# A change to a kernel

A Trainium2 kernel in raw Bass. Each change is traced through the code before it is run; then its result is given, and at the end why.

## The inputs

From the reference program:

~~~python
D_MODEL = 1024
BATCH = 1
SEQ = 1024
DEPTH = 2
GRID_W = 64
CTX_LEN = 256
D_MIX = 2 * D_MODEL
SSD_HEADS = 16
SSD_HEAD_DIM = 64
SSD_WIDTH = SSD_HEADS * SSD_HEAD_DIM
SSD_GROUPS = 4
SSD_HPG = SSD_HEADS // SSD_GROUPS
SSD_STATE = 128
SSD_GN = SSD_GROUPS * SSD_STATE
SSD_XBC = SSD_WIDTH + 2 * SSD_GN
SSD_DT = 2 * SSD_HEADS
SSD_CHUNK = 128
SHORT_CONV = 3
DIFF_HEADS = 4
DIFF_DIM = 64
DIFF_WIDTH = DIFF_HEADS * 2 * DIFF_DIM
DIFF_SCALE = DIFF_DIM ** -0.5
Q_BLOCK = 128
ROPE_BASE = 10000.0
ROPE_FREQS = DIFF_DIM // 4
HY_WIDTH = D_MIX - SSD_WIDTH - DIFF_WIDTH
HY_ORDER = 2
HY_BANDS = 16
HY_EMB = 1 + 2 * HY_BANDS
HY_HIDDEN = 64
HY_DECAY_FAST = 0.3
HY_DECAY_SLOW = 1.5
HY_DECAY_TARGET = 1e-2
HY_MIN_DECAY = math.log(HY_DECAY_TARGET) / HY_DECAY_SLOW
HY_MAX_DECAY = math.log(HY_DECAY_TARGET) / HY_DECAY_FAST
IN_SIZES = (SSD_WIDTH, SSD_XBC, SSD_DT, DIFF_WIDTH, DIFF_WIDTH, DIFF_WIDTH, DIFF_WIDTH, 3 * HY_WIDTH, HY_WIDTH)
N_IN = sum(IN_SIZES)
~~~

The reference program's inputs, by name, type and shape:

~~~text
x: float32 [1, 1024, 1024]
c: float32 [1, 1024]
ctx: float32 [1, 256, 1024]
c_ctx: float32 [1024]
w_ada: float32 [2, 1024, 3072]
b_ada: float32 [2, 3072]
w_in: float32 [2, 1024, 7200]
ssd_conv_w: float32 [2, 3, 2048]
ssd_conv_b: float32 [2, 2048]
ssd_dt_bias: float32 [2, 2, 16]
ssd_a_log: float32 [2, 2, 16]
ssd_d: float32 [2, 16]
ssd_norm_w: float32 [2, 1024]
diff_lambda: float32 [2, 4, 64]
hy_conv_w: float32 [2, 3, 1536]
hy_conv_b: float32 [2, 1536]
hy_w1: float32 [2, 33, 64]
hy_b1: float32 [2, 64]
hy_w2: float32 [2, 64, 64]
hy_b2: float32 [2, 64]
hy_w3: float32 [2, 64, 2048]
hy_b3: float32 [2, 2048]
hy_freq: float32 [2, 64]
hy_bias: float32 [2, 2, 512]
w_out: float32 [2, 2048, 1024]
ln_g: float32 [2, 1024]
ln_b: float32 [2, 1024]
~~~

## The kernel

This version passes the check below. Parts that the changes do not touch are left out, as marked.

~~~python
import math
from contextlib import ExitStack, contextmanager
import numpy as np
import concourse.bass as bass
from concourse import mybir
F32 = mybir.dt.float32
F32R = mybir.dt.float32r
ACT = mybir.ActivationFunctionType
ALU = mybir.AluOpType
AX = mybir.AxisListType
P = 128
D = 1024
# ... lines 13 to 23 left out
ORDER = 2
# ... lines 25 to 113 left out
def stage(nc, *names):
    with ExitStack() as ctx:
        sems = [ctx.enter_context(nc.semaphore(n)) for n in names]
        yield ctx, sems
        nums = sorted(s.num for s in sems)
# ... lines 119 to 124 left out
def sb(nc, ctx, name, shape, dtype=F32):
    return ctx.enter_context(nc.sbuf_tensor(name, list(shape), dtype))
def ps(nc, ctx, name, cols):
    return ctx.enter_context(nc.psum_tensor(name, [P, cols], F32))
# ... lines 129 to 131 left out
def norm_stage(nc, tag, u_hi, u_lo, ident, src_lat, src_ctx, c, c_ctx, w_ada, b_ada, mod_dram):
    NCH = 3 * D // GW
    with stage(nc, tag + "c_in", tag + "wada0", tag + "wada1", tag + "bada", tag + "cond_ready",
               tag + "mod_mm", tag + "mod_ready", tag + "modT_mm", tag + "modT_ready",
               tag + "h_in_ctx", tag + "h_in_lat0", tag + "h_in_lat1", tag + "var_ready", tag + "std_ready", tag + "xn_ready",
               tag + "xT_ready", tag + "hi_ready", tag + "u_ready", tag + "lo_ready", tag + "dve_step", tag + "stored") as (ctx, sems):
        (c_in, wada0, wada1, bada, cond_ready, mod_mm, mod_ready, modT_mm, modT_ready, h_in_ctx, h_in_lat0, h_in_lat1, var_ready,
         std_ready, xn_ready, xT_ready, hi_ready, u_ready, lo_ready, dve_step, stored) = sems
# ... lines 140 to 153 left out
        with nc.Block() as block:
            @block.sync
            def _(sp):
                with nc.allow_non_contiguous_dma(reason="two vectors onto the partitions"):
                    sp.dma_start(cond[:, :, 0], c_ctx.rearrange("(k p) -> p k", p=P)).then_inc(c_in, 16)
                    sp.dma_start(cond[:, :, 1], c[0].rearrange("(k p) -> p k", p=P)).then_inc(c_in, 16)
                sp.dma_start(xn[:, 0:CT], src_ctx.rearrange("(t p) n -> p t n", p=P)).then_inc(h_in_ctx, 16)
                for half, h_in in enumerate((h_in_lat0, h_in_lat1)):
                    t = 4 * half
                    sp.dma_start(xn[:, CT + t:CT + t + 4], src_lat[t * P:(t + 4) * P].rearrange("(t p) n -> p t n", p=P)).then_inc(h_in, 16)
                sp.dma_start(ba[:, :], b_ada.partition_broadcast(2)).then_inc(bada, 16)
                for j in range(NCH):
                    if j >= 2:
                        sp.wait_ge(mod_mm, j - 1)
                    sp.dma_start(wa[:, j % 2], w_ada[:, j * GW:(j + 1) * GW].rearrange("(k p) n -> p k n", p=P)).then_inc(wada[j % 2], 16)
                sp.wait_ge(mod_ready, NCH)
                sp.dma_start(mod_dram, mod[:, 2 * D:3 * D]).then_inc(stored, 16)
                sp.wait_ge(stored, 16)
            @block.scalar
            def _(act):
                act.wait_ge(c_in, 32)
                act.activation(cond[:], cond[:], ACT.Silu).then_inc(cond_ready, 1)
                for t in range(TT):
                    act.wait_ge(var_ready, t + 1)
                    act.activation(mv[:, t, 2:3], mv[:, t, 1:2], ACT.Sqrt).then_inc(std_ready, 1)
                act.wait_ge(modT_ready, 1)
                n = 0
                for b in batches:
                    for k in range(KD):
                        act.wait_ge(xT_ready, n + 1)
                        w = len(b) * P
                        scale = modT[:, KD + k, (b[0] >= CT):(b[0] >= CT) + 1]
                        shift = modT[:, k, (b[0] >= CT):(b[0] >= CT) + 1]
                        x = px[:, (n % 4) * BANK:(n % 4) * BANK + w]
                        act.activation(u_hi[:, k, b[0] * P:b[0] * P + w], x, ACT.Identity, scale=scale, bias=shift).then_inc(hi_ready, 1)
                        if n >= 4:
                            act.wait_ge(lo_ready, n - 3)
                        act.activation(u[:, n % 4, 0:w], x, ACT.Identity, scale=scale, bias=shift).then_inc(u_ready, 1)
                        n += 1
            @block.vector
            def _(dve):
# ... lines 195 to 230 left out
            @block.tensor
            def _(pe):
                pe.wait_ge(cond_ready, 1)
                for j in range(NCH):
                    pe.wait_ge(wada[j % 2], 16 * (j // 2 + 1))
                    if j >= 2:
                        pe.wait_ge(mod_ready, j - 1)
                    for k in range(KD):
                        mm = pe.matmul(pm[0:2, (j % 2) * BANK:(j % 2 + 1) * BANK], cond[:, k], wa[:, j % 2, k], start=(k == 0), stop=(k == KD - 1))
                    mm.then_inc(mod_mm, 1)
                pe.wait_ge(mod_ready, NCH)
                for k in range(2 * KD):
                    mm = pe.transpose(pT[:, 2 * k:2 * k + 2], mod[:, k * P:(k + 1) * P], ident[0:2, 0:2])
                mm.then_inc(modT_mm, 1)
                n = 0
                for b in batches:
                    pe.wait_ge(xn_ready, b[-1] + 1)
                    for k in range(KD):
                        if n >= 4:
                            pe.wait_ge(u_ready, n - 3)
                        for i, t in enumerate(b):
                            mm = pe.transpose(px[:, (n % 4) * BANK + i * P:(n % 4) * BANK + (i + 1) * P], xn[:, t, k * P:(k + 1) * P], ident[:, :])
                        mm.then_inc(xT_ready, 1)
                        n += 1
def filter_work(chunks, pieces):
# ... lines 256 to 267 left out
    for c, (J, o, q, tok) in enumerate(chunks + [(0, 0, 0, 0)]):
# ... lines 269 to 271 left out
        for s in range(max(J, J_prev) // 2):
            if s < J // 2:
                put("PE", "E", c, s, 0.9, ("ACT", "S", 1, pieces - 1), ("DVE", "W", 0, 0), *([("DVE", "E", c, s - 1)] if s else []))
                put("DVE", "E", c, s, 1.5 if s == 0 else 0.8, ("PE", "E", c, s), ("SP", "DEC", c - o, 0))
                put("ACT", "Q", c, s, 0.7, ("DVE", "E", c, s))
                put("POOL", "A", c, s, 1.6, ("ACT", "Q", c, s))
# ... lines 278 to 286 left out
        if J:
            put("PE", "N", c, 0, 0.5, ("POOL", "A", c, J // 2 - 1))
            put("ACT", "RS", c, 0, 3.4, ("PE", "N", c, 0))
            for lvl, cost in enumerate((4.9, 5.4, 3.3, 2.5, 1.7) if J == 8 else (1.6,)):
                put("DVE", "B", c, lvl, cost, *([("SP", "ST", prev, 0)] if c else []))
    return work, needs
POINTS = 4
def weave(tiles, n_rope, chunks, pieces):
    work, needs = filter_work(chunks, pieces)
    slots = {e: [[] for _ in range(len(tiles) + 1)] for e in work}
    slots["PE"] = [[[] for _ in range(POINTS)] for _ in range(len(tiles) + 1)]
# ... lines 298 to 324 left out
    for m, (on_pe, on_dve, on_act) in enumerate(tiles):
        for p in range(POINTS):
# ... lines 327 to 331 left out
            for _ in range(2):
# ... lines 333 to 348 left out
def project_stage(nc, tag, u_hi, u_lo, w_in, runs, convs, swap_d, cos_d, sin_d, tri, feat_d, decay_d, filters, w1_d, b1_d, w2_d, b2_d, w3_d, b3_d, freq_d, bias_d):
    CW = P
    n_taps = sum(bias.shape[0] // P for _, bias in convs)
# ... lines 352 to 368 left out
    with stage(nc, tag + "w0_in", tag + "w1_in", tag + "tables_in", tag + "w_rounded", tag + "w_split", tag + "pad_ready", tag + "acc_ready", tag + "acc_free",
               tag + "swapped", tag + "conv_step", tag + "finished", tag + "silu_done", tag + "ctx_copied", tag + "qk_rounded", tag + "qk_split",
               tag + "stored0", tag + "stored1", tag + "mlp_in", tag + "w3_in", tag + "mat_in", tag + "dec_in", tag + "bias_in", tag + "mlp_mm", tag + "mlp_step", tag + "sin_done",
               tag + "w_step", tag + "e_mm", tag + "e_ready", tag + "fixed", tag + "squared", tag + "sq_added", tag + "norm_mm", tag + "norm_step", tag + "dft_step", tag + "r_ready",
               tag + "k_mm", tag + "k_read", tag + "skip_added", tag + "k_step", tag + "k_stored") as (ctx, sems):
        (w0_in, w1_in, tables_in, w_rounded, w_split, pad_ready, acc_ready, acc_free, swapped, conv_step, finished, silu_done, ctx_copied, qk_rounded, qk_split,
         stored0, stored1, mlp_in, w3_in, mat_in, dec_in, bias_in, mlp_mm, mlp_step, sin_done, w_step, e_mm, e_ready, fixed, squared, sq_added, norm_mm, norm_step, dft_step, r_ready,
         k_mm, k_read, skip_added, k_step, k_stored) = sems
# ... lines 377 to 395 left out
        R = sb(nc, ctx, tag + "R", [P, 8, 2, 2 * CW])
        Tm = sb(nc, ctx, tag + "Tm", [P, 16, 2 * CW])
# ... lines 398 to 404 left out
        spare = R[:].rearrange("p j a n -> p (j a n)")
# ... lines 406 to 412 left out
        with nc.Block() as block:
            @block.sync
            def _(sp):
                def filter_load(kind, a):
# ... lines 417 to 430 left out
                    elif kind == "BI":
                        J, o, q, tok = chunks[a]
                        sp.wait_ge(r_ready, a + 1)
# ... lines 434 to 467 left out
            @block.gpsimd
            def _(pool):
                def filter_sum(c, s):
                    J, o, q, tok = chunks[c]
                    x = turns_before[c] + s
                    if x == 0:
                        pool.wait_ge(stored0, 16 * (n_rope // 2))
                        pool.wait_ge(stored1, 16 * (n_rope // 2))
                    pool.wait_ge(squared, x + 1)
                    if s == 0:
                        if c:
                            pool.wait_ge(norm_mm, c)
                        pool.tensor_tensor(sum_sq, sq[:, 0:2 * CW], sq[:, 2 * CW:4 * CW], ALU.add).then_inc(sq_added, 2)
                    else:
                        for half in range(2):
                            pool.wait_ge(sq_added, 2 * x + half)
                            pool.tensor_tensor(sum_sq, sum_sq, sq[:, half * 2 * CW:(half + 1) * 2 * CW], ALU.add).then_inc(sq_added, 1)
                pool.wait_ge(pad_ready, 1)
                for m in range(NT):
                    for item, c, s in slots["POOL"][m]:
                        filter_sum(c, s)
                    pool.wait_ge(w_in_sem[m % 2], 16 * (m // 2 + 1))
                    if m >= 2:
                        pool.wait_ge(acc_ready, m - 1)
                    pool.tensor_tensor(w_hi[:, m % 2], wt[:, m % 2], zero[:].unsqueeze(2).to_broadcast([P, KD, P]), ALU.add).then_inc(w_rounded, 1)
                    pool.wait_ge(w_rounded, m + 1)
                    pool.tensor_tensor(w_lo[:, m % 2], wt[:, m % 2], w_hi[:, m % 2], ALU.subtract).then_inc(w_split, 1)
                for item, c, s in slots["POOL"][NT]:
                    filter_sum(c, s)
            @block.tensor
            def _(pe):
# ... lines 499 to 534 left out
                def spectra(c, s):
                    J, o, q, tok = chunks[c]
                    x = turns_before[c] + s
                    if s == 0:
                        pe.wait_ge(mat_in, 16 * (1 + (J != chunks[0][0])))
                        pe.wait_ge(norm_step, 2 * c + 1)
                        pe.wait_ge(r_ready, c + 1)
                    else:
                        pe.wait_ge(k_read, x)
                    for kk in range(2):
                        k = 2 * s + kk
                        for e in range(2):
                            out, cols = S1[:, (2 * kk + e) * CW:(2 * kk + e + 1) * CW], slice(e * CW, (e + 1) * CW)
                            if e and k == 0:
                                pe.matmul(out, mats[:, 4 * J], R[:, 0, 0, cols], start=True, stop=False)
                                pe.matmul(out, mats[:, 4 * J + 1], R[:, 0, 0, 0:CW], start=False, stop=False)
                            else:
                                pe.matmul(out, mats[:, 4 * k + 2 * e], R[:, k, 0, cols], start=True, stop=False)
                            mm = pe.matmul(out, mats[:, 4 * k + 2 * e + 1], R[:, k, 1, cols], start=False, stop=True)
# ... lines 554 to 589 left out
            @block.scalar
            def _(act):
# ... lines 592 to 611 left out
                def filter_act(kind, a, b):
                    if kind == "S":
                        sine(a, b)
                    elif kind == "Q":
# ... lines 616 to 658 left out
            @block.vector
            def _(dve):
                do = Steps(dve, dft_step)
                levels = {}
# ... lines 663 to 702 left out
                def transform(c, lvl):
                    J, o, q, tok = chunks[c]
                    if lvl == 0:
# ... lines 706 to 712 left out
                        levels[c] = butterfly_levels(do, J, eo[:], R, Tm)
                    next(levels[c])
                    if lvl == (4 if J == 8 else 0):
                        dve.sem_inc(r_ready, 1)
# ... lines 717 to 785 left out
def v_dt_stage(nc, tag, u_hi, u_lo, w_in, tri, ident, dt_bias, a_log, v_d, las_d, small):
    to_end, whole, grow = (small[:, i] for i in range(3))
    H2 = 2 * HEADS
    with stage(nc, tag + "wv_in", tag + "wdt_in", tag + "wdt_split", tag + "wv_rounded", tag + "wv_split", tag + "vec_in", tag + "v_mm", tag + "v_copied", tag + "v_out", tag + "dt_mm", tag + "dt_copied", tag + "dtT_mm",
               tag + "dve_step", tag + "act_step", tag + "la_mm", tag + "la_ready", tag + "laT_mm", tag + "laT_ready", tag + "ldt_step", tag + "la_out") as (ctx, sems):
        wv_in, wdt_in, wdt_split, wv_rounded, wv_split, vec_in, v_mm, v_copied, v_out, dt_mm, dt_copied, dtT_mm, dve_step, act_step, la_mm, la_ready, laT_mm, laT_ready, ldt_step, la_out = sems
# ... lines 792 to 812 left out
        flat = "p t h -> p (t h)"
        lam = pl[:, 0:N].rearrange("p (t h) -> p t h", h=H2)
        end = pl[:, BANK:BANK + N].rearrange("p (t h) -> p t h", h=H2)
        with nc.Block() as block:
            @block.sync
            def _(sp):
                with nc.allow_non_contiguous_dma(reason="128 columns of w_in"):
                    sp.dma_start(wdt[:], w_in[:, DT0:DT0 + P].rearrange("(k p) n -> p k n", p=P)).then_inc(wdt_in, 16)
                sp.dma_start(bias[:], dt_bias.rearrange("a h -> (a h)").partition_broadcast(P)).then_inc(vec_in, 16)
                sp.dma_start(alog[:], a_log.rearrange("a h -> (a h)").partition_broadcast(P)).then_inc(vec_in, 16)
                sp.dma_start(wv[:], w_in[:, V0:V0 + HYW].rearrange("(k p) n -> p k n", p=P)).then_inc(wv_in, 16)
                sp.wait_ge(laT_ready, 3)
                sp.dma_start(las_d.rearrange("a h t -> h a t"), laS[:].bitcast(F32)).then_inc(la_out, 16)
                sp.wait_ge(la_out, 16)
            @block.tensor
            def _(pe):
# ... lines 829 to 858 left out
            @block.gpsimd
            def _(pool):
                pool.wait_ge(wv_in, 16)
                for k in range(0, KD):
                    pool.tensor_copy(wv_s[0][:, k], wv[:, k]).then_inc(wv_rounded, 1)
                    pool.wait_ge(wv_rounded, k + 1)
                    pool.tensor_tensor(wv_s[1][:, k], wv[:, k], wv_s[0][:, k], ALU.subtract).then_inc(wv_split, 1)
            @block.scalar
            def _(act):
                act.wait_ge(vec_in, 32)
                act.activation(alog[:], alog[:], ACT.Exp).then_inc(act_step, 1)
                act.wait_ge(dve_step, 2)
                act.activation(tmp[:, 1], tmp[:, 1], ACT.Exp, scale=-1.0).then_inc(act_step, 1)
                act.wait_ge(act_step, 2)
                act.activation(tmp[:, 1], tmp[:, 1], ACT.Ln, bias=1.0).then_inc(act_step, 1)
                act.wait_ge(ldt_step, 1)
                act.activation(ldt[:].rearrange(flat), ldt[:].rearrange(flat), ACT.Ln).then_inc(ldt_step, 1)
                for t in range(TT):
                    act.wait_ge(v_mm, t + 1)
                    act.activation(vb[:, t], pv[:, (t % 2) * BANK:(t % 2 + 1) * BANK], ACT.Copy).then_inc(v_copied, 1)
                    act.wait_ge(v_copied, t + 1)
                    act.dma_start(v_d[t * P:(t + 1) * P], vb[:, t]).then_inc(v_out, 16)
                act.wait_ge(dve_step, 8)
                act.activation(to_end.rearrange(flat), to_end.rearrange(flat), ACT.Exp).then_inc(act_step, 1)
                act.activation(whole.rearrange(flat), pl[:, BANK:BANK + N], ACT.Exp).then_inc(act_step, 1)
                act.activation(grow, la, ACT.Exp)
                act.wait_ge(v_out, 16 * TT)
            @block.vector
            def _(dve):
# ... lines 888 to 904 left out
                dve.tensor_tensor(dt.rearrange(flat), tmp[:, 1], tmp[:, 2], ALU.add).then_inc(dve_step, 1)
# ... lines 906 to 909 left out
                dve.tensor_scalar(ldt[:].rearrange(flat), dt.rearrange(flat), 1e-37, None, ALU.max).then_inc(ldt_step, 1)
# ... lines 911 to 923 left out
                dve.tensor_tensor(to_end.rearrange(flat), to_end.rearrange(flat), dt.rearrange(flat), ALU.mult).then_inc(dve_step, 1)
R2 = math.sqrt(0.5)
C1, C3 = math.cos(math.pi / 8), math.cos(3 * math.pi / 8)
class Steps:
    def __init__(self, engine, sem):
        self.engine, self.sem, self.n = engine, sem, 0
    def add(self, out, a, b):
        self.engine.tensor_tensor(out, a, b, ALU.add).then_inc(self.sem, 1)
        self.n += 1
    def sub(self, out, a, b):
        self.engine.tensor_tensor(out, a, b, ALU.subtract).then_inc(self.sem, 1)
        self.n += 1
    def scale(self, out, a, s):
        self.engine.tensor_scalar(out, a, s, None, ALU.mult).then_inc(self.sem, 1)
        self.n += 1
    def axpy(self, out, s, a, b, op=ALU.add):
        self.engine.scalar_tensor_tensor(out, a, s, b, ALU.mult, op).then_inc(self.sem, 1)
# ... lines 941 to 947 stand in the diff
        return R[:, k, 1]
    if J == 2:
        do.add(r(0), u[:, 0], u[:, 1])
        do.sub(w(0), u[:, 0], u[:, 1])
        do.scale(R[:, 1], u[:, 0:2], 1.0)
        do.level()
        yield
        return
# ... lines 956 to 964 stand in the diff
    do.sub(r(4), s[:, 0], s[:, 2])
    do.sub(w(4), s[:, 1], s[:, 3])
    do.add(Tm[:, 14:16], s[:, 0:2], s[:, 2:4])
    do.sub(r(2), d[:, 1], d[:, 3])
    do.add(w(2), d[:, 1], d[:, 3])
    do.axpy(r(1), R2, a2, u[:, 0])
    do.axpy(r(3), -R2, a2, u[:, 0])
    do.axpy(w(1), R2, b2, u[:, 4])
# ... lines 973 to 977 left out
    do.level()
    yield
    do.add(r(0), Tm[:, 14], Tm[:, 15])
    do.sub(w(0), Tm[:, 14], Tm[:, 15])
# ... lines 982 to 987 left out
    do.level()
# ... lines 989 to 991 left out
    do.sub(r(7), r(1), Tm[:, 10])
    do.sub(r(5), r(3), Tm[:, 9])
    do.sub(w(7), Tm[:, 12], w(1))
    do.sub(w(5), Tm[:, 13], w(3))
    do.level()
    yield
    do.add(r(1), r(1), Tm[:, 10])
    do.add(r(3), r(3), Tm[:, 9])
    do.add(w(1), Tm[:, 12], w(1))
    do.add(w(3), Tm[:, 13], w(3))
    do.level()
    yield
# ... lines 1004 to 1010 stand in the diff
        return Q[:, k, 1]
    def t(i):
        return Tm[:, i]
    if J == 2:
        do.add(t(0), q(0), v(0))
        do.sub(t(1), q(0), v(0))
        do.level()
        yield
        do.add(y[:, 0:2], Tm[:, 0:2], Q[:, 1])
        do.level()
        yield
        return
    for at, k in ((0, 1), (4, 3), (10, 2)):
        do.add(Tm[:, at:at + 2], Q[:, k], Q[:, 8 - k])
        do.sub(Tm[:, at + 2:at + 4], Q[:, k], Q[:, 8 - k])
    do.add(t(8), q(0), v(0))
    do.sub(t(9), q(0), v(0))
    do.level()
    yield
    do.add(Q[:, 0], Tm[:, 8:10], Q[:, 4])
    do.sub(Q[:, 1], Tm[:, 8:10], Q[:, 4])
    do.scale(t(14), t(12), R2)
    do.add(q(2), t(0), t(4))
    do.sub(v(2), t(3), t(7))
    do.sub(q(3), t(0), t(4))
# ... lines 1036 to 1040 left out
    do.level()
# ... lines 1042 to 1049 left out
    do.sub(y[:, 4], q(0), t(10))
    do.add(y[:, 2], q(1), t(13))
    do.sub(y[:, 6], q(1), t(13))
    do.add(t(0), q(3), v(3))
    do.sub(t(4), v(3), q(3))
    do.level()
    yield
    do.add(t(1), q(7), t(15))
    do.sub(t(2), t(15), q(7))
    do.add(t(3), v(7), t(5))
    do.sub(t(6), t(5), v(7))
    do.add(y[:, 1], v(0), t(8))
    do.sub(y[:, 5], v(0), t(8))
    do.add(y[:, 3], v(1), t(9))
    do.sub(y[:, 7], v(1), t(9))
    do.add(y[:, 0], y[:, 0], q(2))
    do.add(y[:, 4], y[:, 4], v(2))
    do.axpy(y[:, 2], R2, t(0), y[:, 2])
# ... lines 1068 to 1078 stand in the diff
        pass
TURN_IN = {0: (1,), 1: (2, 3), 2: (4,), 3: (5,), 4: (6,), 5: (7,), 6: (8,), 7: (9,), 8: (10,), 9: (11,), 10: (12,), 11: (13,), 12: (14,), 13: (15,)}
FIRST_STEP = 3
def matrix_block(k, i):
    return i if k == 0 else 4 + 3 * (k - 1) + (0, 1, 1, 2)[i]
def attention_hyena_stage(nc, tag, layer, first_tile, ident, lam_vecs, qk_d, v_d, gate_d, hp_d, kf_d, fwd_d, inv_d, o_d):
    tiles = list(range(first_tile, TT))
    nq = len(tiles)
    t0 = first_tile * P
    units = [(h, q) for h in range(AH) for q in tiles]
    NU = len(units)
    J = LAT // P
    phases = [(c, o) for pair in (0, 2) for o in range(ORDER) for c in (pair, pair + 1)]
    NS = 4 * len(phases)
    rows_in = [(x, c, half) for x, c in ((0, 0), (0, 1), (1, 0), (1, 1), (0, 2), (1, 2), (0, 3), (1, 3)) for half in range(2)]
    NI = max(NU + 4, FIRST_STEP + NS + 2)
    def keys(q):
        return CTX if q < CT else T
# ... lines 1097 to 1102 stand in the diff
    before = [sum(batches[:n]) for n in range(NU + 1)]
    with stage(nc, tag + "lam_in", tag + "s00_in", tag + "s01_in", tag + "s10_in", tag + "s11_in", tag + "v0_in", tag + "v1_in",
               tag + "lam_step", tag + "lam_exp", tag + "scored", tag + "maxed", tag + "exped", tag + "mix_step", tag + "mixed", tag + "turned",
               tag + "turned_copied", tag + "pv_done", tag + "squared", tag + "log_done", tag + "rms_ready", tag + "scaled", tag + "o_turned",
# ... lines 1107 to 1117 stand in the diff
        q_s = sb(nc, ctx, tag + "q", [P, 2, 2, T], F32R)
        k_hi = sb(nc, ctx, tag + "k_hi", [P, 2, 2, T], F32R)
        k_lo = sb(nc, ctx, tag + "k_lo", [P, 2, 2, T], F32R)
        g_s = sb(nc, ctx, tag + "g", [P, 2, T])
        v_s = sb(nc, ctx, tag + "v", [P, 2, TT, P])
        prob = sb(nc, ctx, tag + "prob", [P, 3, T])
        mix = sb(nc, ctx, tag + "mix", [P, 2, T])
        mixT = sb(nc, ctx, tag + "mixT", [P, TT, P])
# ... lines 1126 to 1141 left out
        R = sb(nc, ctx, tag + "R", [P, 2, J, 2, P])
        Tm = sb(nc, ctx, tag + "Tm", [P, 16, P])
# ... lines 1144 to 1152 left out
        def flat(buf, c):
            return buf[:, c].rearrange("p j n -> p (j n)")
        with nc.Block() as block:
            @block.sync
            def _(sp):
# ... lines 1158 to 1175 left out
                def load_spectra(n):
                    p, s = divmod(n, 4)
                    c, o = phases[p]
                    if n >= 2:
                        sp.wait_ge(y_ready, n - 1)
                    sp.dma_start(K[:, n % 2], kf_d[o][:, 4 * s:4 * s + 4, P * c:P * (c + 1)]).then_inc(k_in[n % 2], 16)
                    if s == 0:
                        sp.dma_start(kn[:], kf_d[o][:, 2 * J, P * c:P * (c + 1)]).then_inc(kn_in, 16)
                sp.dma_start(flat(u, 0), chunk_rows(0)).then_inc(u_in[0], 16)
                sp.dma_start(lv[:], lam_vecs.partition_broadcast(P)).then_inc(lam_in, 16)
                load(0)
                sp.dma_start(fwd[:], fwd_d).then_inc(mats_in, 16)
                sp.dma_start(flat(u, 1), chunk_rows(1)).then_inc(u_in[1], 16)
                for n in range(2):
                    load_spectra(n)
                sp.dma_start(inv[:], inv_d).then_inc(mats_in, 16)
                for c in range(2):
                    sp.dma_start(flat(x, c), chunk_rows(4 + c)).then_inc(x_in[c], 16)
                load(1)
                for c in range(2, 4):
                    sp.dma_start(flat(u, c), chunk_rows(c)).then_inc(u_in[c], 16)
                    sp.dma_start(flat(x, c), chunk_rows(4 + c)).then_inc(x_in[c], 16)
                for i in range(NI):
# ... lines 1199 to 1202 left out
                    if back_at >= 0 and back_at % 4 == 0 and back_at // 4 < len(phases):
                        p = back_at // 4
                        c, o = phases[p]
                        if o == 0:
                            sp.wait_ge(z_step, c + 1)
                            sp.dma_start(flat(x, c), chunk_rows(8 + c)).then_inc(x_in[c], 16)
                        else:
                            sp.wait_ge(out_ready, c + 1)
                            sp.dma_start(o_d[1536 + P * c:1536 + P * (c + 1), CTX:T], flat(u, c)).then_inc(hy_stored, 16)
# ... lines 1212 to 1218 left out
                sp.wait_ge(hy_stored, 64)
            @block.tensor
            def _(pe):
# ... lines 1222 to 1236 left out
                def turn(n, b, with_out):
                    h, q = units[n]
                    if b == 0:
                        pe.wait_ge(mixed, n + 1)
                        pe.wait_ge(rows_copied, rows_before(n + 2))
# ... lines 1242 to 1264 left out
                def turn_rows(n):
                    which, c, half = rows_in[n]
                    if half == 0:
                        pe.wait_ge((u_in, x_in)[which][c], 16)
                    if n:
                        pe.wait_ge(rows_copied, n)
                    for j in range(4 * half, 4 * half + 4):
                        mm = pe.transpose(pT[:, (j % 4) * P:(j % 4 + 1) * P], (u, x)[which][:, c, j], ident[:, :])
                    mm.then_inc(rows_turned, 1)
                def forward(n):
                    p, s = divmod(n, 4)
                    f = phases[p][0] % 2
                    if n == 0:
                        pe.wait_ge(mats_in, 32)
                    if s == 0:
                        pe.wait_ge(r_ready, p + 1)
                    if n:
                        pe.wait_ge(q_copied, n)
                    for k in (2 * s, 2 * s + 1):
                        for part in range(2):
                            out = pH[:, (2 * (k % 2) + part) * P:(2 * (k % 2) + part + 1) * P]
                            pe.matmul(out, fwd[:, matrix_block(k, 2 * part)], R[:, f, k, 0], start=True, stop=False)
                            mm = pe.matmul(out, fwd[:, matrix_block(k, 2 * part + 1)], R[:, f, k, 1], start=False, stop=True)
                    mm.then_inc(x_mm, 1)
                def backward(n):
                    p, s = divmod(n, 4)
                    c, o = phases[p]
                    f = c % 2
                    pe.wait_ge(y_ready, n + 1)
                    for k in (2 * s, 2 * s + 1):
                        for part in range(2):
                            out = pH[:, (2 * (k % 2) + part) * P:(2 * (k % 2) + part + 1) * P]
                            for i in range(2):
                                m = inv[:, matrix_block(k, 2 * part + i)]
                                left, right = (m, R[:, f, k, i]) if o == 0 else (R[:, f, k, i], m)
                                mm = pe.matmul(out, left, right, start=(i == 0), stop=(i == 1))
                    mm.then_inc(q_mm, 1)
# ... lines 1302 to 1330 left out
            @block.scalar
            def _(act):
# ... lines 1333 to 1352 left out
                def copy_rows(n):
                    which, c, half = rows_in[n]
                    act.wait_ge(rows_turned, n + 1)
                    act.activation((u, x)[which][:, c, 4 * half:4 * half + 4].rearrange("p j n -> p (j n)"), pT[:, 0:BANK], ACT.Copy).then_inc(rows_copied, 1)
                def copy_back(n):
                    p, s = divmod(n, 4)
                    act.wait_ge(q_mm, n + 1)
                    act.activation(R[:, phases[p][0] % 2, 2 * s:2 * s + 2].rearrange("p k a n -> p (k a n)"), pH[:, 0:BANK], ACT.Copy).then_inc(q_copied, 1)
# ... lines 1361 to 1363 left out
                for i in range(NI + 1):
# ... lines 1365 to 1370 left out
                        norm(i - 3)
                    if turning > 2:
                        copy(i - 2, 1)
                    if i < NU:
                        exp(i, 0)
                    if turning:
                        copy(i - 2, turning - 1)
                    if i < NU:
# ... lines 1379 to 1384 stand in the diff
                levels = {}
                dve.memset(cst[:, 0:1], RMS_EPS)
                dve.memset(cst[:, 1:2], math.log(1.0 - lam_init(layer))).then_inc(lam_step, 1)
                dve.wait_ge(lam_in, 16)
                dve.tensor_tensor(lt[:], lv[:, 0:4:2], lv[:, 1:4:2], ALU.mult).then_inc(lam_step, 1)
                dve.wait_ge(lam_step, 2)
                dve.tensor_reduce(lam[:, 0:2], lt[:], AX.X, ALU.add).then_inc(lam_step, 1)
                dve.wait_ge(lam_exp, 1)
# ... lines 1393 to 1422 left out
                def products(n):
                    p, s = divmod(n, 4)
                    f = phases[p][0] % 2
                    xs = pH[:].rearrange("p (k a n) -> p k a n", k=2, a=2)
                    kr, ki = (K[:, n % 2, i:4:2].unsqueeze(2).to_broadcast([P, 2, 2, P]) for i in range(2))
                    y = R[:, f, 2 * s:2 * s + 2]
                    dve.wait_ge(k_in[n % 2], 16 * (n // 2 + 1))
                    dve.wait_ge(x_mm, n + 1)
                    if n:
                        dve.wait_ge(y_ready, n)
                    if s == 0:
                        dve.wait_ge(kn_in, 16 * (p + 1))
                        dve.tensor_tensor(y[:, 1], xs[:, 1], kr[:, 1], ALU.mult).then_inc(prod_step, 1)
                        dve.tensor_tensor(y[:, 0, 0], xs[:, 0, 0], K[:, n % 2, 0], ALU.mult).then_inc(prod_step, 1)
                        dve.tensor_tensor(y[:, 0, 1], xs[:, 0, 1], kn[:], ALU.mult).then_inc(prod_step, 1)
                    else:
                        dve.tensor_tensor(y, xs, kr, ALU.mult).then_inc(prod_step, 3)
                    dve.tensor_tensor(pt[:], xs, ki, ALU.mult).then_inc(prod_step, 1)
                    dve.wait_ge(prod_step, 5 * n + 4)
                    dve.tensor_tensor(y[:, :, 0], y[:, :, 0], pt[:, :, 1], ALU.subtract).then_inc(prod_step, 1)
                    dve.tensor_tensor(y[:, :, 1], y[:, :, 1], pt[:, :, 0], ALU.add).then_inc(y_ready, 1)
                def backs(p, first, last):
# ... lines 1445 to 1469 stand in the diff
                for i in range(NI):
                    if i < NU:
                        maximum(i, 0)
                    if 3 <= i < NU + 3:
                        scale(i - 3)
                    if 1 <= i < NU + 1:
                        combine(i - 1)
                    if step_of(i) is not None:
# ... lines 1478 to 1483 left out
                    if part < 2 and 0 <= p - 1 < len(phases):
                        backs(p - 1, *((0, 2), (2, 5))[part])
                    if part >= 2 and 0 <= p + 1 < len(phases):
                        forth(p + 1, *((0, 2), (2, 5))[part - 2])
def ssd_stage(nc, tag, first_tile, tri, ident, small, skip, sel_d, xbc_d, las_d, gate_z, o_d):
# ... lines 1489 to 1496 left out
    needed = list(dict.fromkeys(c for _, c, _ in steps))
# ... lines 1498 to 1506 left out
    with stage(nc, tag + "xb0_in", tag + "xb1_in", tag + "o0_in", tag + "o1_in", tag + "o2_in", tag + "seg0_in", tag + "seg1_in", tag + "seg2_in", tag + "seg3_in", tag + "skip_in", tag + "sel_in",
               tag + "zeroed", tag + "built", tag + "picked", tag + "turned", tag + "x_copied", tag + "end_scaled", tag + "state_mm", tag + "state_ready",
               tag + "diffed", tag + "cb_mm", tag + "cb_copied", tag + "exped", tag + "u_mm", tag + "u_scaled", tag + "w_ready", tag + "y_mm", tag + "skipped", tag + "gated",
               tag + "stored0", tag + "stored1") as (ctx, sems):
        (xb0_in, xb1_in, o0_in, o1_in, o2_in, seg0_in, seg1_in, seg2_in, seg3_in, skip_in, sel_in, zeroed, built, picked, turned, x_copied, end_scaled, state_mm, state_ready,
         diffed, cb_mm, cb_copied, exped, u_mm, u_scaled, w_ready, y_mm, skipped, gated, stored0, stored1) = sems
# ... lines 1513 to 1536 left out
        with nc.Block() as block:
            @block.sync
            def _(sp):
# ... lines 1540 to 1585 left out
            @block.tensor
            def _(pe):
# ... lines 1588 to 1600 left out
                def step(g, n):
                    d, c, nxt = steps[n]
                    at = 2 * NSTEP * g + n
                    pe.wait_ge(end_scaled, TT * g + needed.index(c) + 1)
# ... lines 1605 to 1672 left out
            @block.scalar
            def _(act):
# ... lines 1675 to 1710 left out
            @block.gpsimd
            def _(pool):
                def prep(g, p):
                    c = needed[p]
                    if p == 0:
                        pool.wait_ge(picked, g + 1)
                        if g:
                            pool.wait_ge(state_mm, 2 * NSTEP * g)
                    pool.wait_ge(x_copied, TT * g + p + 1)
                    x = tok[:, g % 2, c, 0:XG].rearrange("p (h e) -> p h e", h=HPG).unsqueeze(1).to_broadcast([P, 2, HPG, HD])
                    pool.tensor_tensor(xend[:, c], x, mine[:, g % 2, 0, c].unsqueeze(3).to_broadcast([P, 2, HPG, HD]), ALU.mult).then_inc(end_scaled, 1)
                for tick in range(TICKS):
                    g, j = divmod(tick, NO)
                    for p in preps(j) if g < GROUPS else []:
                        prep(g, p)
            @block.vector
            def _(dve):
# ... lines 1728 to 1798 left out
def hyena_stage(nc, tag, J, tok0, ident, hp_d, kf_d, fwd_d, inv_d, o_d):
    n = J * P
    CTS = HYW // P
    HALF = HYW // 2
    with stage(nc, tag + "v_in", tag + "x1_in", tag + "x2_in", tag + "mats_in", tag + "k0_in", tag + "k1_in", tag + "turned", tag + "tok_ready",
               tag + "dft_step", tag + "r_ready", tag + "x_mm", tag + "x_read", tag + "prod_step", tag + "y_ready", tag + "q_mm", tag + "q_ready",
               tag + "z_step", tag + "out_ready", tag + "stored") as (ctx, sems):
        (v_in, x1_in, x2_in, mats_in, k0_in, k1_in, turned, tok_ready, dft_step, r_ready, x_mm, x_read, prod_step, y_ready, q_mm, q_ready,
         z_step, out_ready, stored) = sems
# ... lines 1808 to 1812 left out
        R = sb(nc, ctx, tag + "R", [P, 2, J, 2, HALF])
        Tm = sb(nc, ctx, tag + "Tm", [P, 2, 16, HALF])
# ... lines 1815 to 1822 left out
        with nc.Block() as block:
            @block.sync
            def _(sp):
                sp.dma_start(xg[:], rows(0)).then_inc(v_in, 16)
                sp.dma_start(x1T, rows(HYW)).then_inc(x1_in, 16)
                sp.dma_start(fwd[:], fwd_d[:, 0:4 * J]).then_inc(mats_in, 16)
                sp.dma_start(K[:], kf_d[0]).then_inc(k_in[0], 16)
                sp.dma_start(inv[:], inv_d).then_inc(mats_in, 16)
                sp.wait_ge(tok_ready, 2 * J)
                sp.dma_start(xg[:], rows(2 * HYW)).then_inc(x2_in, 16)
                sp.wait_ge(y_ready, 2 * J)
                sp.dma_start(K[:], kf_d[1]).then_inc(k_in[1], 16)
                for h in range(2):
                    sp.wait_ge(out_ready, h + 1)
                    sp.dma_start(o_d[1536 + h * HALF:1536 + (h + 1) * HALF, tok0:tok0 + n].rearrange("(c p) t -> p c t", p=P), xg[:, 2 * h:2 * h + 2]).then_inc(stored, 16)
                sp.wait_ge(stored, 32)
            @block.tensor
            def _(pe):
# ... lines 1841 to 1852 left out
                pe.wait_ge(mats_in, 32)
                def forward(i):
                    o, h, k = turns[i]
                    if k == 0:
                        pe.wait_ge(r_ready, 2 * o + h + 1)
# ... lines 1858 to 1860 left out
                    for part in range(2):
                        out = pX[:, (i % 4) * BANK + part * HALF:(i % 4) * BANK + (part + 1) * HALF]
                        pe.matmul(out, fwd[:, 4 * k + 2 * part], R[:, h, k, 0], start=True, stop=False)
                        mm = pe.matmul(out, fwd[:, 4 * k + 2 * part + 1], R[:, h, k, 1], start=False, stop=True)
                    mm.then_inc(x_mm, 1)
                def backward(i):
                    o, h, k = turns[i]
                    pe.wait_ge(y_ready, i + 1)
                    if i >= 4:
                        pe.wait_ge(q_ready, i - 3)
                    for part in range(2):
                        at = (i % 4) * BANK + part * HALF
                        m1, m2 = inv[:, 4 * k + 2 * part], inv[:, 4 * k + 2 * part + 1]
                        if o == 0:
                            pe.matmul(pQ[:, at:at + HALF], m1, R[:, h, k, 0], start=True, stop=False)
                            mm = pe.matmul(pQ[:, at:at + HALF], m2, R[:, h, k, 1], start=False, stop=True)
                        else:
                            for ct in range(CTS // 2):
                                out = pQ[:, at + ct * P:at + (ct + 1) * P]
                                pe.matmul(out, R[:, h, k, 0, ct * P:(ct + 1) * P], m1, start=True, stop=False)
                                mm = pe.matmul(out, R[:, h, k, 1, ct * P:(ct + 1) * P], m2, start=False, stop=True)
                    mm.then_inc(q_mm, 1)
# ... lines 1883 to 1889 left out
            @block.scalar
            def _(act):
                for i in range(2 * J):
                    act.wait_ge(turned, i + 1)
                    dst = u[:, :, i] if i < J else x1[:, :, i - J]
                    act.activation(dst, pX[:, (i % 2) * BANK:(i % 2) * BANK + HYW].rearrange("p (h n) -> p h n", h=2), ACT.Copy).then_inc(tok_ready, 1)
                for i, (o, h, k) in enumerate(turns):
                    act.wait_ge(q_mm, i + 1)
                    act.activation(R[:, h, k].rearrange("p a n -> p (a n)"), pQ[:, (i % 4) * BANK:(i % 4 + 1) * BANK], ACT.Copy).then_inc(q_ready, 1)
            @block.vector
            def _(dve):
                do = Steps(dve, dft_step)
                dve.wait_ge(tok_ready, 2 * J)
                def forth(o, h):
                    butterfly(do, J, u[:, h], R[:, h], Tm[:, h])
                    do.level()
                    dve.sem_inc(r_ready, 1)
                def products(o, h):
                    dve.wait_ge(k_in[o], 16)
                    for k in range(J):
# ... lines 1910 to 1913 left out
                        dve.wait_ge(x_mm, i + 1)
                        if i >= 2:
                            dve.wait_ge(y_ready, i - 1)
                        if k == 0:
                            dve.tensor_tensor(t[:, 0], x[:, 0], kr, ALU.mult).then_inc(prod_step, 1)
                            dve.tensor_tensor(t[:, 1], x[:, 1], kn, ALU.mult).then_inc(prod_step, 1)
                        else:
                            dve.tensor_tensor(t[:, 0:2], x, kr.unsqueeze(1).to_broadcast([P, 2, HALF]), ALU.mult).then_inc(prod_step, 2)
                        dve.tensor_tensor(t[:, 2:4], x, ki.unsqueeze(1).to_broadcast([P, 2, HALF]), ALU.mult).then_inc(x_read, 1)
                        dve.wait_ge(prod_step, 3 * i + 2)
                        dve.wait_ge(x_read, i + 1)
                        dve.tensor_tensor(R[:, h, k, 0], t[:, 0], t[:, 3], ALU.subtract).then_inc(prod_step, 1)
                        dve.tensor_tensor(R[:, h, k, 1], t[:, 1], t[:, 2], ALU.add).then_inc(y_ready, 1)
                def back(o, h):
                    dve.wait_ge(prod_step, 3 * (2 * o + h + 1) * J)
                    dve.wait_ge(y_ready, (2 * o + h + 1) * J)
                    dve.wait_ge(q_ready, (2 * o + h + 1) * J)
                    butterfly_back(do, J, R[:, h], Tm[:, h], u[:, h])
                    if o == 0:
                        dve.tensor_tensor(u[:, h], u[:, h], x1[:, h], ALU.mult).then_inc(z_step, 1)
                        dve.wait_ge(z_step, h + 1)
                    else:
                        dve.wait_ge(x2_in, 16)
                        x4 = xg[:, 2 * h:2 * h + 2].rearrange("p c (j q) -> p j c q", q=P)
                        dve.tensor_tensor(x4, x4, u[:, h].rearrange("p j (c q) -> p j c q", q=P), ALU.mult).then_inc(out_ready, 1)
# ... lines 1939 to 1950 left out
def output_stage(nc, tag, first_tile, tri, o_d, w_out, norm_w, mod_d, ln_g, ln_b, h_lat, h_ctx, dst_lat, dst_ctx):
    tiles = list(range(first_tile, TT))
    NT = len(tiles)
    with stage(nc, tag + "w0_in", tag + "w1_in", tag + "w2_in", tag + "nw_in", tag + "vec_in", tag + "o_in", tag + "h_in", tag + "w_rounded", tag + "w_split", tag + "o_rounded", tag + "o_split", tag + "squared",
               tag + "sq_mm", tag + "out_mm", tag + "ms_ready", tag + "rms_ready", tag + "a_read", tag + "b_read", tag + "h_read", tag + "step",
               tag + "var_ready", tag + "std_ready", tag + "done", tag + "stored0", tag + "stored1") as (ctx, sems):
        (w0_in, w1_in, w2_in, nw_in, vec_in, o_in, h_in, w_rounded, w_split, o_rounded, o_split, squared, sq_mm, out_mm, ms_ready, rms_ready, a_read, b_read, h_read, step,
         var_ready, std_ready, done, stored0, stored1) = sems
# ... lines 1959 to 1977 left out
        with nc.Block() as block:
            @block.sync
            def _(sp):
# ... lines 1981 to 2007 left out
            @block.tensor
            def _(pe):
                for i in range(NT):
                    s = i % 2
                    pe.wait_ge(squared, i + 1)
                    if i:
                        pe.wait_ge(ms_ready, i)
                    for k in range(SSD_TILES):
                        mm = pe.matmul(pR[:, 0:1], sq[:, k], tri[:, 2, 0:1], start=(k == 0), stop=(k == SSD_TILES - 1))
                    mm.then_inc(sq_mm, 1)
                    pe.wait_ge(o_split, i + 1)
                    if i:
                        pe.wait_ge(a_read, i)
                    for acc, first, last in ((pA, 0, SSD_TILES), (pB, SSD_TILES, KM)):
                        if first and i:
                            pe.wait_ge(b_read, i)
                        for k in range(first, last):
                            if i == 0:
                                pe.wait_ge(w_split, k + 1)
                            for n, (op, wp) in enumerate(PASSES):
                                for c in range(0, D, BANK):
                                    mm = pe.matmul(acc[:, c:c + BANK], (o_hi, o_lo)[op][:, s, k], (w_hi, w_lo)[wp][:, k, c:c + BANK],
                                                   start=(k == first and n == 0), stop=(k == last - 1 and n == 2))
                        mm.then_inc(out_mm, 1)
            @block.scalar
            def _(act):
# ... lines 2034 to 2064 left out
            @block.vector
            def _(dve):
                def split(i):
# ... lines 2068 to 2071 left out
                for k in range(KM):
# ... lines 2073 to 2078 left out
                    if k == 1:
                        split(0)
                dve.wait_ge(vec_in, 64)
                n = 0
                for i, t in enumerate(tiles):
# ... lines 2084 to 2093 left out
                    if i + 1 < NT:
                        split(i + 1)
# ... lines 2096 to 2119 left out
def hybrid_backbone(nc, a, out):
# ... lines 2121 to 2133 left out
    with ExitStack() as ctx:
# ... lines 2135 to 2137 left out
        with stage(nc, "const_in") as (_, (const_in,)):
            with nc.Block() as block:
                @block.sync
                def _(sp):
                    sp.dma_start(ident[:], a["c_ident"]).then_inc(const_in, 16)
                    sp.dma_start(tri[:], a["c_tri"]).then_inc(const_in, 16)
                    sp.wait_ge(const_in, 32)
# ... lines 2145 to 2187 left out
~~~

## The check

Each version is built for the chip and then run in the instruction-level simulator with its race detector on. The run must end, and the outputs must be finite and agree with the reference within bounds. A version can fail by a data race, a semaphore race, a deadlock, NaN or inf, wrong values, a read of memory that it has not written, or a refusal by the build. The simulator fills memory that was never written with NaN and refuses most reads of bytes that still belong to an earlier tile.

## Change 1, to the kernel above

~~~diff
--- before.py
+++ after.py
@@ -941,7 +941,11 @@
         self.n += 1
     def level(self):
         self.engine.wait_ge(self.sem, self.n)
-def butterfly_levels(do, J, u, R, Tm):
+def butterfly_differences(do, u, Tm):
+    for j in (1, 2, 3):
+        do.sub(Tm[:, 7 + j], u[:, j], u[:, 8 - j])
+        do.add(Tm[:, 10 + j], u[:, j], u[:, 8 - j])
+def butterfly_levels(do, J, u, R, Tm, split=False):
     def r(k):
         return R[:, k, 0]
     def w(k):
@@ -956,9 +960,8 @@
     s, d = Tm[:, 0:4], Tm[:, 4:8]
     do.add(s, u[:, 0:4], u[:, 4:8])
     do.sub(d, u[:, 0:4], u[:, 4:8])
-    for j in (1, 2, 3):
-        do.sub(Tm[:, 7 + j], u[:, j], u[:, 8 - j])
-        do.add(Tm[:, 10 + j], u[:, j], u[:, 8 - j])
+    if not split:
+        butterfly_differences(do, u, Tm)
     do.level()
     yield
     a1, a2, a3, b1, b2, b3 = (Tm[:, i] for i in range(8, 14))
@@ -1004,7 +1007,13 @@
 def butterfly(do, J, u, R, Tm):
     for level in butterfly_levels(do, J, u, R, Tm):
         pass
-def butterfly_back_levels(do, J, Q, Tm, y):
+def butterfly_last(do, Tm, y):
+    do.add(y[:, 1], y[:, 1], Tm[:, 1])
+    do.add(y[:, 7], y[:, 7], Tm[:, 2])
+    do.add(y[:, 3], y[:, 3], Tm[:, 3])
+    do.add(y[:, 5], y[:, 5], Tm[:, 6])
+    do.level()
+def butterfly_back_levels(do, J, Q, Tm, y, split=False):
     def q(k):
         return Q[:, k, 0]
     def v(k):
@@ -1068,11 +1077,8 @@
     do.axpy(y[:, 6], R2, t(4), y[:, 6])
     do.level()
     yield
-    do.add(y[:, 1], y[:, 1], t(1))
-    do.add(y[:, 7], y[:, 7], t(2))
-    do.add(y[:, 3], y[:, 3], t(3))
-    do.add(y[:, 5], y[:, 5], t(6))
-    do.level()
+    if not split:
+        butterfly_last(do, Tm, y)
     yield
 def butterfly_back(do, J, Q, Tm, y):
     for level in butterfly_back_levels(do, J, Q, Tm, y):
@@ -1097,6 +1103,8 @@
     def step_of(i):
         n = i - FIRST_STEP
         return n if 0 <= n < NS else None
+    def pool_steps(p):
+        return 6 * (p + 1) + 4 * max(p - 1, 0)
     def rows_before(i):
         return 1 + sum(len(TURN_IN.get(t, ())) for t in range(i))
     batches = [-(-keys(q) // BANK) for _, q in units]
@@ -1107,11 +1115,11 @@
                tag + "gated", tag + "stored0", tag + "stored1",
                *(tag + "u%d_in" % c for c in range(4)), *(tag + "x%d_in" % c for c in range(4)), *(tag + "k%d_in" % c for c in range(2)), tag + "kn_in",
                tag + "mats_in", tag + "rows_turned", tag + "rows_copied", tag + "dft_step", tag + "r_ready", tag + "x_mm", tag + "prod_step", tag + "y_ready",
-               tag + "q_mm", tag + "q_copied", tag + "z_step", tag + "out_ready", tag + "hy_stored") as (ctx, sems):
+               tag + "q_mm", tag + "q_copied", tag + "back_done", tag + "pool_step", tag + "z_step", tag + "out_ready", tag + "hy_stored") as (ctx, sems):
         (lam_in, s00_in, s01_in, s10_in, s11_in, v0_in, v1_in, lam_step, lam_exp, scored, maxed, exped, mix_step, mixed, turned, turned_copied,
          pv_done, squared, log_done, rms_ready, scaled, o_turned, gated, stored0, stored1) = sems[:25]
         u_in, x_in, k_in = sems[25:29], sems[29:33], sems[33:35]
-        (kn_in, mats_in, rows_turned, rows_copied, dft_step, r_ready, x_mm, prod_step, y_ready, q_mm, q_copied, z_step, out_ready, hy_stored) = sems[35:]
+        (kn_in, mats_in, rows_turned, rows_copied, dft_step, r_ready, x_mm, prod_step, y_ready, q_mm, q_copied, back_done, pool_step, z_step, out_ready, hy_stored) = sems[35:]
         stored = (stored0, stored1)
         score_in = ((s00_in, s01_in), (s10_in, s11_in))
         value_in = (v0_in, v1_in)
@@ -1379,6 +1387,32 @@
                         exp(i, 1)
                     for r in TURN_IN.get(i, ()):
                         copy_rows(r)
+            @block.gpsimd
+            def _(pool):
+                do = Steps(pool, pool_step)
+                def finish(p):
+                    c, o = phases[p]
+                    pool.wait_ge(back_done, p + 1)
+                    butterfly_last(do, Tm, u[:, c])
+                    if o == 0:
+                        pool.wait_ge(rows_copied, rows_in.index((1, c, 1)) + 1)
+                        pool.tensor_tensor(flat(u, c), flat(u, c), flat(x, c), ALU.mult).then_inc(z_step, 1)
+                        pool.wait_ge(z_step, c + 1)
+                    else:
+                        pool.wait_ge(x_in[c], 32)
+                        pool.tensor_tensor(flat(u, c), flat(u, c), flat(x, c), ALU.mult).then_inc(out_ready, 1)
+                def differences(p):
+                    c, o = phases[p]
+                    if o == 0:
+                        pool.wait_ge(rows_copied, rows_in.index((0, c, 1)) + 1)
+                    if p == 1:
+                        pool.wait_ge(r_ready, 1)
+                    butterfly_differences(do, u[:, c], Tm)
+                for p in range(-2, len(phases)):
+                    if p >= 0:
+                        finish(p)
+                    if p + 2 < len(phases):
+                        differences(p + 2)
             @block.vector
             def _(dve):
                 do = Steps(dve, dft_step)
@@ -1445,25 +1479,24 @@
                     c, o = phases[p]
                     if first == 0:
                         dve.wait_ge(q_copied, 4 * p + 4)
-                        levels[p, 1] = butterfly_back_levels(do, J, R[:, c % 2], Tm, u[:, c])
+                        levels[p, 1] = butterfly_back_levels(do, J, R[:, c % 2], Tm, u[:, c], split=True)
                     for lvl in range(first, last):
                         next(levels[p, 1], None)
                     if last == 5:
-                        if o == 0:
-                            dve.wait_ge(rows_copied, rows_in.index((1, c, 1)) + 1)
-                            dve.tensor_tensor(flat(u, c), flat(u, c), flat(x, c), ALU.mult).then_inc(z_step, 1)
-                        else:
-                            dve.wait_ge(x_in[c], 32)
-                            dve.tensor_tensor(flat(u, c), flat(u, c), flat(x, c), ALU.mult).then_inc(out_ready, 1)
+                        dve.sem_inc(back_done, 1)
                 def forth(p, first, last):
                     c, o = phases[p]
                     if first == 0:
                         if o == 0:
                             dve.wait_ge(rows_copied, rows_in.index((0, c, 1)) + 1)
+                            if c >= 2:
+                                dve.wait_ge(out_ready, c - 1)
                         else:
                             dve.wait_ge(z_step, c + 1)
-                        levels[p, 0] = butterfly_levels(do, J, u[:, c], R[:, c % 2], Tm)
+                        levels[p, 0] = butterfly_levels(do, J, u[:, c], R[:, c % 2], Tm, split=True)
                     for lvl in range(first, last):
+                        if lvl == 1:
+                            dve.wait_ge(pool_step, pool_steps(p))
                         next(levels[p, 0])
                     if last == 5:
                         dve.sem_inc(r_ready, 1)
~~~

### Trace

1. The diff in order.
 - `butterfly_differences`: six ops writing `Tm` 8..13 from `u`, taken out of `butterfly_levels` when `split`.
 - `butterfly_last`: four adds on `y` 1, 7, 3, 5 from `Tm` 1, 2, 3, 6, plus `do.level()`, skipped in the back levels when `split`.
 - `pool_steps(p)`: a count formula.
 - Semaphores `back_done` and `pool_step` are added to names and unpacking.
 - A new gpsimd block: `finish`, `differences`, loop p = -2..7.
 - `backs`: the product moves to Pool; `dve.sem_inc(back_done, 1)`.
 - `forth`: new `out_ready` wait for c >= 2, and a `pool_step` wait before level 1.

2. Names and unsplit callers. Two names are added at the same place in the name list and in the `sems[35:]` unpacking, so the earlier slices keep their positions. `hyena_stage` and `transform` call with `split=False`: the six ops and the four adds come in the old order, the last with its `level()`. For J == 2 both generators return before reaching the moved lines. Closed.

3. Operands. Pool runs `tensor_tensor` on `u`, `x` and `Tm`, all SBUF. The Trainium skill page on GPSIMD forbids only PSUM there, and each core works on its own 16 partitions. Slices match: `Tm[:, i]` and `u[:, c, j]` are [P, 128]; `flat` is [P, 1024]. Legal.

4. Counts. Pool order is D0, D1, F0, D2, F1, D3, F2, D4, ..., F5, D7, F6, F7, where D adds 6 and F adds 4. After D0: 6, formula 6. After D1: 12, formula 12. After D2: 22, formula 18+4. After D3: 32, formula 24+8. After D7: 48+24 = 72, formula 6*8+4*6. Pool cannot slip past a count while skipping an op, since all increments come from one FIFO queue. Closed.

5. DVE order. Phases are (0,0),(1,0),(0,1),(1,1),(2,0),(3,0),(2,1),(3,1). The loop does `backs(p - 1)` in parts 0, 1 and `forth(p + 1)` in parts 2, 3, so: forth 0, forth 1, backs 0, forth 2, backs 1, ..., forth 7, backs 6, backs 7. Nothing follows in `forth` after 7.

6. Does D overwrite `Tm` 8..13 while DVE still reads them? D0 is first; forth 0 level 0 writes only `Tm` 0..7, and level 1 waits for 6. D1 waits `r_ready` 1, signalled after forth 0's last `level()`. D(p+2) follows F(p)'s wait on `back_done` p+1, which follows forth(p+1) and backs(p) on DVE. Forth(p+2) level 0 touches only 0..7. Backs(p+1) writes 8..13 only after forth(p+2) has passed the `pool_step` wait. Disjoint or ordered for p = 0, 3 and 5.

7. Does forth(p+2) level 0 overwrite `Tm` 1, 2, 3, 6 before F(p) reads them? Forth 2: `z_step` >= 1, from F0. Forth 3: `z_step` >= 2, from F1. Forth 4 (c=2): `out_ready` >= 1, from F2. Forth 5: `out_ready` >= 2, from F3. Forth 6: `z_step` >= 3, F4. Forth 7: `z_step` >= 4, F5. Pool's `do.level()` before each product retires the four adds. All six are held.

8. The ends. F6 and F7 have no forth 8 or 9 behind them. After backs 6, DVE does `sem_inc(back_done, 1)`, and its next users of `Tm` are backs 7: `do.add(Tm[:, at:at + 2], ...)` and `do.sub(Tm[:, at + 2:at + 4], ...)` with `at` 0 and 4 write 0..7. F6 reads `Tm` 1, 2, 3, 6. Is the pair ordered? Backs 7 waits `q_copied` >= 32, which comes from PE after `y_ready`, itself from DVE `products`. No Pool increment is in that chain, so this wait does not close it.

9. Another path for that pair. Backs 6 ends at step 29, i = 32; backs 7 starts at step 32, i = 35. Sync waits for F6 through `sp.wait_ge(out_ready, c + 1)` with c = 2. `NI` is at least 37, so phase 7's store must be reached by i = 36 and phase 6's, four iterations earlier, by i = 32. Sync then goes on to left-out lines 1212 to 1218, where the attention outputs should be stored with `stored0/1`. NU is at least 32, so DVE calls `scale(30)` and `scale(31)` at i = 33 and 34, before backs 7. If the gating of unit n waits for the store of unit n-2 and is reached by DVE, F6 is ordered before backs 7 through Sync. The waits in `scale` and those stores are left out, so this chain is plausible but not shown.

10. `u` and `x`. F(p) writes `u[:, c]`, which D(p) read; D(p) was complete at forth(p) level 1, before `back_done`. D(p+2) with o == 1 reads the product: F0 waits `z_step` c+1 before D2. The reload of `x` waits `z_step`, now incremented by the Pool product that reads `x`. The final product waits `x_in[c]` 32 on the engine that uses it. The `rows_copied` wait moved with the product: index (1,0,1) is 5, so 6. D4's row wait is for (0,2,1), index 9. Each moved read carries its wait.

11. Same-engine order on Pool. Each add in `butterfly_last` touches its own slice; the product comes after `level()`. D1 to D2, both writing 8..13, are ordered through forth 1's wait and `back_done` 1. `sem_inc(back_done)` is a sequencer op, but the `level()` before it waits for every increment of level 3, so the trailing-nop warning does not bite; the split fifth level issues nothing.

12. Deadlock? F2 needs `x_in[0]` 32, issued by Sync after F0's `z_step`. D4 comes after F2 and needs rows copied at i = 7. Forth 4 needs F2, whose `back_done` 3 precedes it on DVE. Sync's waits for F(p) need only backs(p), rows and the x load. No cycle appears.

13. Forecast. Counts, `Tm` hand-overs in the middle phases and the product's waits hold. The riskiest access is F6's read of `Tm` 1, 2, 3, 6 against backs 7; no printed line orders it directly, and only `out_ready` on Sync followed by the attention stores can. The timing of that chain (i = 32 against i = 35) favours it. A pass is somewhat more likely, with a data race on `Tm` as the alternative.

Verdict before the run: it passes the check (chance of passing: 62 in 100).

### Result

The version failed with a data race.

~~~text
RaceCondition: Single-core race (core 0)
WRITE(l0_at_Tm) without proper synchronization with prior op READ(l0_at_Tm) which is Pool instruction #268, but this WRITE is only synchronized with Pool instructions through #267.
Prior Instruction I-11587 :  PL TensorTensor wait:S[l0_at_back_done]>=7 out=[dt.float32@l0_at_hu_set+2176:[[4096, 128], [1, 128]]] in=[dt.float32@l0_at_hu_set+2176:[[4096, 128], [1, 128]], dt.float32@l0_at_Tm_set+128:[[2048, 128], [1, 128]]] op=AluOpType.add  update:S[l0_at_pool_step]++1
Current Instruction I-13148 : DVE TensorTensor wait:S[l0_at_q_copied]>=32 out=[dt.float32@l0_at_Tm_set:[[2048, 128], [1, 256]]] in=[dt.float32@l0_at_R_set+2304:[[4096, 128], [1, 256]], dt.float32@l0_at_R_set+3840:[[4096, 128], [1, 256]]] op=AluOpType.add  update:S[l0_at_dft_step]++1
~~~

## Trying a fix

Step 8 named this pair. Pool #268, waiting for `back_done` 7, is F6's first add, reading `Tm` 1; the DVE write of `Tm` 0:2, waiting for `q_copied` 32, opens backs 7. Step 9's path did not order them. Backs 7 needs F6's `out_ready` 3.

~~~diff
--- before.py
+++ after.py
@@ -1480,4 +1480,6 @@
                     if first == 0:
                         dve.wait_ge(q_copied, 4 * p + 4)
+                        if p == len(phases) - 1:
+                            dve.wait_ge(out_ready, c)
                         levels[p, 1] = butterfly_back_levels(do, J, R[:, c % 2], Tm, u[:, c], split=True)
                     for lvl in range(first, last):
~~~

Phase 7 has c = 3, and F2, F3 and F6 raise `out_ready` to 3. F6's product follows its `do.level()`, so its `Tm` reads have ended. Every earlier backs(p) follows a forth(p+1) that waited for F(p-1). F7's increment needs `back_done` 8, after the new wait. F6 needs only backs 6 and the reload of `x`, so no cycle appears. A hidden fault in left-out lines remains the main risk. Chance of passing: 88 in 100.

The patched version passed the check.

The run confirms that the wait cures the race and that no second fault shows; it was not run on a chip. Waiting for `out_ready` also holds backs 7 behind F6's product, though only the adds read `Tm`, so that overlap is given up. "Every earlier backs(p)" leaves out backs 0, which has no F(-1). "F6 needs only backs 6 and the reload" omits D7, ahead of it on Pool.

## Why change 1 failed

Engines are ordered only by semaphores, as the Trainium skill's overview has it. Before the change the last four adds ran on the Vector engine, and their `do.level()` came before its next write to `Tm`. A chip could be harmed too, since a late Pool would read overwritten data; not run.

The trace in hindsight. Step 8 found the exact pair, though `q_copied` is raised by the Scalar engine in `copy_back`, after the `q_mm` of PE, and not by PE itself; that link adds no Pool increment. Step 9 then went wrong. It built a chain through `sp.wait_ge(out_ready, c + 1)` and attention stores to `scale`; only that first wait is printed, the links from it to the Vector engine are not, and the run shows no such order. Step 13 let that and "i = 32 against i = 35" outweigh step 8. A distance in loop trips is not an order.

Printed code was enough to decline the pass. Each `forth` that reuses `Tm` after a `finish` has the new `dve.wait_ge(out_ready, c - 1)` or the `z_step` wait that was already there. `backs` received no wait on Pool, so the one hand-over without a following `forth` had no direct wait. The patched version adds just that one, and passes.

The counts recomputed from the printed code hold: 72 Pool steps through D7, row waits 6 and 10, and the phase order. Step 7's six hand-overs also agree with the code.

To carry over. When part of a software-pipelined loop moves to another engine and shares scratch with it, check the last iterations separately: a hand-over wait placed in the next prologue vanishes where no next prologue exists. Do not count a gap in loop trips as an order.
